# A change to a kernel

A Trainium2 kernel in raw Bass. Each change is traced through the code before it is run; then its result is given, and at the end why.

## The inputs

From the reference program:

~~~python
D_MODEL = 1024
BATCH = 1
SEQ = 256
DEPTH = 2
GRID_W = 64
CTX_LEN = 256
N_MIXERS = 3
NORM_EPS = 1e-6
CHUNK = 64
GLA_HEADS = 4
GLA_KEY = D_MODEL // 2
GLA_VAL = D_MODEL
GLA_DK = GLA_KEY // GLA_HEADS
GLA_DV = GLA_VAL // GLA_HEADS
GLA_RANK = 16
GLA_GATE_NORM = 16.0
GLA_IN = 2 * GLA_KEY + 2 * GLA_VAL + 2 * GLA_RANK
RW_HEAD = 64
RW_HEADS = D_MODEL // RW_HEAD
RW_DECAY_LORA = 64
RW_A_LORA = 64
RW_G_LORA = 160
RW_GN_EPS = 64e-5
MB_INNER = 2 * D_MODEL
MB_HEADDIM = 64
MB_HEADS = MB_INNER // MB_HEADDIM
MB_GROUPS = 4
MB_HPG = MB_HEADS // MB_GROUPS
MB_STATE = 128
MB_BC = MB_GROUPS * MB_STATE
MB_CONV_W = 5
MB_CONV_CH = MB_INNER + 2 * MB_BC
MB_IN = 2 * MB_INNER + 2 * MB_BC + 2 * MB_HEADS
D_FF = 2816
N_EXPERTS = 8
TOP_K = 2
D_FF_EXPERT = 3584
N_GLA = len(range(0, DEPTH, N_MIXERS))
N_RWKV = len(range(1, DEPTH, N_MIXERS))
N_MAMBA = len(range(2, DEPTH, N_MIXERS))
N_DENSE = len(range(0, DEPTH, 2))
N_MOE = len(range(1, DEPTH, 2))
~~~

The reference program's inputs, by name, type and shape:

~~~text
x: float32 [1, 256, 1024]
c: float32 [1, 1024]
ctx: float32 [1, 256, 1024]
c_ctx: float32 [1024]
mod_w: float32 [2, 1024, 6144]
mod_b: float32 [2, 6144]
norm_g: float32 [2, 4, 1024]
gla_w_in: float32 [1, 1024, 3104]
gla_w_g2: float32 [1, 2, 16, 512]
gla_b_g: float32 [1, 2, 512]
gla_norm_g: float32 [1, 256]
gla_w_out: float32 [1, 1024, 1024]
rw_mu: float32 [1, 6, 1024]
rw_w_rkv: float32 [1, 3, 1024, 1024]
rw_w_o: float32 [1, 1024, 1024]
rw_w0: float32 [1, 2, 1024]
rw_w1: float32 [1, 2, 1024, 64]
rw_w2: float32 [1, 2, 64, 1024]
rw_a0: float32 [1, 2, 1024]
rw_a1: float32 [1, 2, 1024, 64]
rw_a2: float32 [1, 2, 64, 1024]
rw_g1: float32 [1, 1024, 160]
rw_g2: float32 [1, 160, 1024]
rw_k_k: float32 [1, 1024]
rw_k_a: float32 [1, 1024]
rw_r_k: float32 [1, 16, 64]
rw_ln_g: float32 [1, 1024]
rw_ln_b: float32 [1, 1024]
mb_w_in: float32 [0, 1024, 5184]
mb_conv_w: float32 [0, 5, 3072]
mb_conv_b: float32 [0, 3072]
mb_dt_bias: float32 [0, 2, 32]
mb_a_log: float32 [0, 2, 32]
mb_d: float32 [0, 32]
mb_norm_g: float32 [0, 2048]
mb_w_out: float32 [0, 2048, 1024]
ff_w_gu: float32 [1, 1024, 5632]
ff_w_d: float32 [1, 2816, 1024]
moe_router: float32 [1, 1024, 8]
moe_w_gu: float32 [1, 8, 1024, 7168]
moe_w_d: float32 [1, 8, 3584, 1024]
~~~

## The kernel

This version passes the check below. Parts that the changes do not touch are left out, as marked.

~~~python
import concourse.bass as bass
from concourse import mybir
from contextlib import ExitStack
import itertools
import numpy as np
F32 = mybir.dt.float32
ALU = mybir.AluOpType
ACT = mybir.ActivationFunctionType
AX = mybir.AxisListType
P = 128
D = 1024
KT = D // P
SEG = 256
# ... lines 14 to 68 left out
NE, FE = 8, 3584
# ... lines 70 to 102 left out
def hybrid_backbone(nc, A, out):
    ctx = ExitStack()
    with ctx:
# ... lines 106 to 112 left out
        ring_arena = sb("ring_arena", RING * SLOT + ARENA)
# ... lines 114 to 118 left out
        ident = sb("ident", P)
        ones = sb("ones", P)
# ... lines 121 to 128 left out
        ps = [banks[:, 512 * i:512 * i + 512] for i in range(8)]
        def at(off, *dims):
            n = 1
            for d in dims:
                n *= d
            assert off + n <= ARENA, (off, n)
            v = arena[:, off:off + n]
            if len(dims) == 2:
                return v.rearrange("p (a b) -> p a b", a=dims[0])
            if len(dims) == 3:
                return v.rearrange("p (a b c) -> p a b c", a=dims[0], b=dims[1])
            return v
# ... lines 141 to 199 left out
        KAM = at(31968, HP)
        def by_pair(v):
            return v.rearrange("p (a b) -> p a b", a=HP)
        scan_tiles = [by_pair(arena[:, 18432 + 512 * n:18432 + 512 * n + 512]) for n in range(22) if not 8 <= n < 12]
        scan_tiles += [by_pair(ring[:, 512 * n:512 * n + 512]) for n in range(RING * SLOT // 512)]
        def double(n):
            return ring[:, 512 * n:512 * n + 1024].rearrange("p (a b) -> p a b", a=HP)
        WORK = []
        ring_tiles, arena_tiles = scan_tiles[18:], scan_tiles[:18]
        RING_NAMES = ("S", "SL", "TT6", "S5")
        ARENA_NAMES = ("Bt0", "Bt1", "Kt", "Lak", "Mrb", "Mrk", "W", "SA", "R")
        for d in range(2):
            WORK.append({name: double(8 * d + 2 * n) for n, name in enumerate(("AI0", "AI1", "Z0", "ZT"))})
            WORK[d].update(zip(RING_NAMES, ring_tiles[16 + d::2]))
            WORK[d].update(zip(ARENA_NAMES, arena_tiles[d::2]))
            WORK[d]["ST"] = X[:, :, CH * d:CH * d + CH]
        V_TOK = [by_pair(std[:, :]), by_pair(rstd[:, :])] + [X[:, :, CH * (2 + n):CH * (2 + n) + CH] for n in range(2)]
        U1 = sqn[:, :].rearrange("p (c a b) -> p c a b", c=SC, a=HP)
        E3 = [at(25088, SC, HP, CH), at(28416, SC, HP, CH)]
        GW2A, GW2B = at(4096, D), at(5120, D)
        HEAD_SUM = chunk_reset[:, 0:HP * 2 * HP].rearrange("p (a b) -> p a b", a=HP)
        HEAD_SPREAD = at(6144, HP, P)
        HEAD_STD, HEAD_RSTD = at(7168, SEG), at(7424, SEG)
        O3 = at(8192, KT, SEG)
        H3 = at(2048, KT, SEG)
        HTM = at(4096, 2, D)
        XG = at(6144, KT, CAP)
        HX = at(7040, FE // P, CAP)
        SX = at(10176, GT_N, CAP)
        YS = at(10960, D)
        HID_TM = at(10176, BLOCK)
        PG = at(11984, 2, CAP)
        PW = at(12208, 2, CAP)
        PWT = at(12432, SEG)
        YA = at(12688, 2, D)
        GAIN_ROW, GAIN_DIAG = [std[:, :], rstd[:, :]], at(7040, KT, P)
# ... lines 236 to 241 stand in the diff
        TRI = at(15216, NE, NE)
        SLOTS = at(15280, P)
        BEFORE = at(15408, P)
        MX = at(15536, 2)
        OT = at(2048, 2, D)
        OVER, BELOW, COUNT = (masks2[:, 16 * n:16 * n + MORE_PARTS] for n in range(3))
        EXPERT = masks2[:, 48:48 + MORE_PARTS].bitcast(mybir.dt.int32)
        COUNTS, SORT_KEY, RANK, ORDER, CAP_ROW, EXCESS, PLACE_ROW = (at(8704 + NE * n, NE) for n in range(7))
        SORT_GT, SORT_EQ, HOT, HOT_TMP = (at(8768 + NE * NE * n, NE, NE) for n in range(4))
        RK_SORTED, CMB_EXPERT = at(9024, 2, NE), at(9040, 2, NE)
        more_i = masks2[:, 64:64 + 2 * MORE_ITEMS + 1].bitcast(mybir.dt.int32)
        MORE_ON, MORE_PART = masks2[:, 96:96 + MORE_ITEMS], masks2[:, 112:112 + MORE_ITEMS]
        PICK = masks2[:, 128:128 + MORE_ITEMS * MORE_PARTS].rearrange("p (a b) -> p a b", a=MORE_ITEMS)
        def unit_places(w_o):
            places = [at(off, UNIT_SLOT) for off in (0, 17664, 19712, 25856, 27904)]
            places += [ring[:, SLOT * (c % RING):SLOT * (c % RING) + SLOT] for c in (w_o + 4, w_o + 5)]
            places += [at(29952, UNIT_SLOT)]
            places += [ring[:, SLOT * (c % RING):SLOT * (c % RING) + SLOT] for c in range(w_o, w_o + 4)]
            places += [at(off, UNIT_SLOT) for off in (21760, 23808, 2048)] + [sqn[:, :]]
            return places + [x_stream[:, UNIT_SLOT * i:UNIT_SLOT * i + UNIT_SLOT] for i in range(2)]
        AFTER_GATE, AFTER_W_O, AFTER_TURN, AFTER_RES = 7, 8, 14, 16
        def unit_number(n, kind, u):
            return UNITS * n + PLACE_IN_NEED[kind, u]
        def unit_view(kind, u, i):
            cols = 2 * GCOLS if kind == "gu" else 2 * D
            return unit_slots[i][:, 0:cols].rearrange("p (k n) -> p k n", k=2)
        def unit_slot(n, kind, u, first):
            return (unit_number(n, kind, u) if first else PLACE_IN_NEED[kind, u]) % UNIT_RING
        def unit_landed(n, kind, u, first):
            place = PLACE_IN_NEED[kind, u]
            if first:
                number = unit_number(n, kind, u)
                return 16 * (landed_before[number % UNIT_RING] + number // UNIT_RING + 1)
            per_item = len(range(place % UNIT_RING, UNITS, UNIT_RING))
            before = len(range(place % UNIT_RING, UNITS * NE, UNIT_RING)) - per_item * NE
            before += landed_before[place % UNIT_RING]
# ... lines 278 to 280 left out
        S = {n: sem(n) for n in (
            "x_in ctx_in x_norm vec_in small_in consts zeroed "
            "ff_mm x_t x_t_out vec_t vec_out csil csil_zero mod_mm mod_copy mod_sel mod_add mod_out "
            "sq_ready sq_used std_ready nt_ready h_ready post_done "
# ... lines 285 to 289 left out
            "h_tm h_tm_out rt_in logits ex_out sel pos route pg xg xg_out sil hid_tm hid_t hh pwt pwt_out yd_out sc sc_out res_t res_out gain_diag gain_mm gain_out fin_ss fin_ms fin_std unit_used "
# ... lines 291 to 342 left out
        def by_chunk(bank):
            return bank[:, 0:SEG].rearrange("p (c t) -> p c t", c=SC)
# ... lines 345 to 372 left out
        chunks, frees, first = [], [], {}
# ... lines 374 to 386 left out
        for name, col, r, at_pj, tiles in (("gla_v", 1024, 1, 13, 4), ("gla_r", 2048, 2, 33, 2)):
            for i, v in enumerate(cols256(w_in_gla[:, col:col + 1024], 4)):
                stream(f"{name}{i}", [v], "pj", at_pj + tiles * i, tiles)
                stream(f"mod{r}_{i}", mod_rounds(0, r)[2 * i:2 * i + 2], "mod_mm", 8 * r + 2 * i, 1)
# ... lines 391 to 397 left out
        for half in range(2):
            for i in range(10):
                stream(f"ff_d{half}_{i}", ffd_views[i:i + 1], "ffd", 10 * half + i, 1)
# ... lines 401 to 449 left out
        def _(sp):
# ... lines 451 to 491 left out
            def slot_given_up(i):
# ... lines 493 to 496 left out
                elif i == AFTER_TURN:
                    sp.wait_ge(S["h_tm"], 4)
# ... lines 499 to 525 left out
        def _(pool):
            g = nc.gpsimd
            n = [0]
            def link(ins):
                n[0] += 1
                ins.then_inc(S["p_chain"], 1)
                pool.wait_ge(S["p_chain"], n[0])
            g.memset(csil[0][:, :, :], 0.0).then_inc(S["csil_zero"], 1)
            link(g.memset(ident[:, :], 0.0))
            g.affine_select(out=ident[:, :], in_=ident[:, :], compare_op=ALU.not_equal, fill=1.0, base=0,
                            pattern=[[-1, P]], channel_multiplier=1).then_inc(S["consts"], 1)
            g.memset(ones[:, :], 1.0).then_inc(S["consts"], 1)
# ... lines 538 to 596 left out
                pool.wait_ge(dv_s[d], DVS.scanned(0))
            pool.dma_start(LG1[:, :, :], A["rw_g1"][0].rearrange("(k p) n -> p k n", p=P)).then_inc(S["rw_small"], 16)
            pool.wait_ge(S["sums"], 4 * SC)
            link(g.memset(HEAD_SUM[:, :, :], 1.0))
            for r in range(2):
                half = HEAD_SUM[CH * r:CH * r + CH, :, :]
                g.affine_select(out=half, in_=half, compare_op=ALU.is_equal, fill=0.0, base=-r,
                                pattern=[[-2, HP], [1, 2 * HP]], channel_multiplier=0).then_inc(S["head_sets"], 1)
            for d in range(2):
                pool.wait_ge(pe_s[d], all_scanned)
                pool.wait_ge(dv_s[d], DVS.scanned(1))
            pool.dma_start(GW2A[:, :], A["rw_g2"][0, 0:P, :]).then_inc(S["rw_small"], 16)
            pool.dma_start(GW2B[0:GRK - P, :], A["rw_g2"][0, P:GRK, :]).then_inc(S["rw_small"], 16)
            pool.dma_start(RT[:, :, :], A["moe_router"][0].rearrange("(k p) n -> p k n", p=P)).then_inc(S["rt_in"], 16)
            spread = HEAD_SPREAD[0:2 * HP, :, :].rearrange("p a (r c) -> p a r c", r=2)
            link(g.memset(HEAD_SPREAD[0:2 * HP, :, :], 1.0))
            g.affine_select(out=spread, in_=spread, compare_op=ALU.is_equal, fill=0.0, base=0,
                            pattern=[[-2, HP], [-1, 2], [0, CH]], channel_multiplier=1).then_inc(S["head_sets"], 1)
            pool.wait_ge(S["post_done"], 4 * KT)
            link(g.memset(TRI[:, :, :], 1.0))
            link(g.memset(BEFORE[:, :], 1.0))
            link(g.memset(YA[:, :, :], 0.0))
            link(g.memset(PWT[:, :], 0.0))
            g.affine_select(out=TRI[:, :, :], in_=TRI[:, :, :], compare_op=ALU.is_gt, fill=0.0, base=0,
                            pattern=[[1, NE], [-1, NE]], channel_multiplier=0).then_inc(S["consts"], 1)
            g.affine_select(out=BEFORE[:, :], in_=BEFORE[:, :], compare_op=ALU.is_gt, fill=0.0, base=0,
                            pattern=[[1, P]], channel_multiplier=-1).then_inc(S["consts"], 1)
            g.iota(SLOTS[:, :], pattern=[[1, P]], base=0, channel_multiplier=0, allow_small_or_imprecise_dtypes=True).then_inc(S["consts"], 1)
            for e in range(NE):
                g.memset(PLACE_ROW[:, e:e + 1], float(PLACES[e]))
                ins = g.memset(CAP_ROW[:, e:e + 1], float(CAPS[e]))
            ins.then_inc(S["consts"], 1)
        @block.tensor
        def _(pe):
            T = nc.tensor
            def stat(n, k, width, bank=7):
# ... lines 633 to 638 stand in the diff
            pe.wait_ge(S["consts"], 6)
            pe.wait_ge(S["vec_in"], 16 * sum(len(p) for p in PACKS))
            for n, pack in enumerate(PACKS):
                rows = sum(r for _, r in pack)
                T.transpose(ps[6][:, n * P:n * P + rows], packs[0:rows, n, :], ident[0:rows, 0:rows]).then_inc(S["vec_t"], 1)
            for name in ("ctx_in", "x_in"):
                pe.wait_ge(S[name], 16)
            def turn_x(k):
                if k >= 6:
                    pe.wait_ge(S["x_t_out"], k - 5)
                for t in range(4):
                    ins = T.transpose(ps[k % 6][:, t * P:t * P + P], x_tm[:, t, k * P:k * P + P], ident[:, :])
                ins.then_inc(S["x_t"], 1)
            def turn_x_hat(k):
                pe.wait_ge(S["x_norm"], 10)
                n = KT + k
                if n < KT + 6:
                    pe.wait_ge(S["x_t_out"], n - 5)
                else:
                    pe.wait_ge(S["nt_ready"], n - KT - 5)
                for t in range(4):
                    ins = T.transpose(ps[n % 6][:, t * P:t * P + P], x_hat[:, t, k * P:k * P + P], ident[:, :])
                ins.then_inc(S["x_t"], 1)
            def mod_step(r, k, bank):
                if r in (1, 2, 5):
                    cid = first[f"mod{r}_{k // 2}"] + k % 2
                else:
                    cid = first[f"mod4_{k}"] if r == 4 else first[f"mod{r}"] + k
                arrived(pe, cid)
                w = slot(cid, 4)
                for j in range(4):
                    ins = T.matmul(bank[32 * j:32 * j + 32, :], csil[0 if r < 3 else 1 if r == 3 else 2][:, k, :], w[:, j, :],
                                   start=(k == 0), stop=(k == KT - 1))
                ins.then_inc(S["mod_mm"], 1)
            def mod_select(r, bank):
                pe.wait_ge(S["mod_copy"], r + 1)
                pick = ident[:, :].rearrange("p (j b) -> p j b", b=32)[:, :, 0:2]
                for c in range(4):
                    ins = T.matmul(bank[:, 0:32].rearrange("p (j c s) -> p j c s", j=4, c=4)[:, :, c, :],
# ... lines 678 to 716 left out
            project(first["gla_k"], H, TOK, 2, first_k=lambda k: pe.wait_ge(S["h_ready"], k + 1))
# ... lines 718 to 731 left out
            def keys_by_token(d):
                pe.wait_ge(S["gla_prep_v"], 5 * d + 5)
                for t in range(4):
# ... lines 735 to 737 left out
                    for h in range(GH):
                        ins = T.transpose(ps[6 + n % 2][:, h * P:h * P + P], E[:, h, t * P:t * P + P], ident[:, :])
# ... lines 740 to 768 left out
            def head_sums(h):
                for vt in range(2):
                    pe.wait_ge(S["fn_sq"], 2 * h + vt + 1)
                    T.matmul(head_sum_bank(h)[:, :], ones[:, :], sq[:, vt * TOK:vt * TOK + TOK],
                             start=(vt == 0), stop=(vt == 1)).then_inc(S["fn_ss"], 1)
            for h in range(GH):
# ... lines 775 to 786 left out
                for vt in range(2):
                    for t in range(4):
                        T.matmul(ps[2 + vt][:, t * P:t * P + P], V[:, t, h * GDV + vt * P:h * GDV + vt * P + P],
                                 ATT[:, h % 2, t * P:t * P + P], start=(t == 0), stop=False, skip_group_check=True)
                for i in range(NCH):
# ... lines 792 to 804 left out
                    if i >= 1:
                        for d in range(2):
# ... lines 807 to 809 left out
                            for vt in range(2):
                                ins = T.matmul(ps[2 + vt][:, c * CH:c * CH + CH], ST[:, d, vt * P:vt * P + P],
                                               QD[d][:, h, c * CH:c * CH + CH], start=False,
                                               stop=(i == NCH - 1 and d == 1), skip_group_check=True)
# ... lines 814 to 829 left out
            def ff_product(name, q, bank, lhs, rhs, fresh, each=None):
                for k in range(4):
                    if each:
                        each(k)
                    ins = T.matmul(ff_bank(bank, q), lhs[:, k, :], rhs[:, k, :], start=(fresh and k == 0), stop=(k == 3),
                                   skip_group_check=True)
# ... lines 836 to 844 left out
            for q in range(FQ):
# ... lines 846 to 852 left out
                ff_product("p1", q, "b", quarter(q, 0, 0), H2[:, 0:4, 0:SEG], True,
                           None if q else lambda k: pe.wait_ge(S["h_ready"], KT + k + 1))
                ff_product("p2", q, "a", quarter(q, 0, 1), H2[:, 4:8, 0:SEG], True,
                           None if q else lambda k: pe.wait_ge(S["h_ready"], KT + k + 5))
# ... lines 857 to 873 left out
            for half in range(2):
                for i in range(last + 1):
                    cid = first[f"ff_d{half}_{i}"]
                    arrived(pe, cid)
                    w = slot(cid, 2)
                    for j in range(KT):
                        cols = slice(SEG * (j % 2), SEG * (j % 2) + SEG)
                        for k in range(2):
                            ins = T.matmul(ps[4 * half + j // 2][:, cols], w[:, k, j * P:j * P + P],
                                           HID[:, 2 * i + k, tok_cols(half)], start=(i == 0 and k == 0 and j % 2 == 0),
                                           stop=(i == last and k == 1), skip_group_check=True)
# ... lines 885 to 950 left out
            def heads(d, half, lhs, rhs, cross, first=True, last=True):
                bank = scan_banks(d, half)
                for p in range(HP):
                    for r in range(2):
                        x = rhs[rows[r], p, :]
                        ins = T.matmul(bank[rows[1 - r if cross and p >= HP // 2 else r], p, 0:x.shape[-1]],
                                       lhs[rows[r], p, :], x, start=first and p % (HP // 2) == 0, stop=last,
                                       skip_group_check=True)
# ... lines 959 to 1057 left out
            def gate(p):
                T.matmul(gate_bank(p), GW2A[:, p * P:p * P + P], G1[:, :], start=True, stop=False, skip_group_check=True)
                T.matmul(gate_bank(p), GW2B[0:GRK - P, p * P:p * P + P], G2, start=False, stop=True,
                         skip_group_check=True).then_inc(S["gate_mm"], 1)
# ... lines 1062 to 1064 left out
                pe.wait_ge(S["u_ready"], p + 1)
                T.matmul(in_chunks(bonus_bank(p)), HEAD_ONES[:, :], U1[:, :, p, :], start=True, stop=True).then_inc(S["b_mm"], 1)
            pe.wait_ge(S["head_sets"], 2)
            pe.wait_ge(S["mean_sub"], 2)
            for p in range(HP):
                pe.wait_ge(S["var_sq"], p + 1)
                T.matmul(ps[2][0:2 * HP, 0:SEG], HEAD_SUM[:, p, :], sq[:, SEG * (p % 4):SEG * (p % 4) + SEG],
                         start=(p == 0), stop=(p == HP - 1)).then_inc(S["var_mm"], 1)
            pe.wait_ge(S["rw_small"], 16 * 3)
            pe.wait_ge(S["mean_sub"], HP)
            pe.wait_ge(S["b_out"], HP)
            for p in range(6):
                if p == 4:
                    pe.wait_ge(S["var_std"], 1)
                gate(p)
            pe.wait_ge(S["head_sets"], 3)
            pe.wait_ge(S["var_rcp"], 1)
            for p in range(HP):
                T.matmul(spread_bank(p), HEAD_SPREAD[0:2 * HP, p, :], HEAD_RSTD[0:2 * HP, :], start=True,
                         stop=True).then_inc(S["spread"], 1)
            assert tile[0] % 6 == 3
            for i in range(4):
                arrived(pe, first["rw_o"] + i)
                w = slot(first["rw_o"] + i, KT)
                for j in range(2):
                    b = next_bank()
                    if 2 * i + j >= 2:
                        stat(7, 2 * i + j - 2, SEG)
                    for k in range(KT):
                        if i + j == 0:
                            pe.wait_ge(S["o_in"], k + 1)
                            if k == 2:
                                gate(6)
                                gate(7)
                        ins = T.matmul(by_chunk(b), w[:, k, j * P:j * P + P], YY[:, :, k, :],
                                       start=(k == 0), stop=(k == KT - 1))
                    ins.then_inc(S["pj"], 1)
# ... lines 1102 to 1107 stand in the diff
                for k in range(4 * (q % 2), 4 * (q % 2) + 4):
# ... lines 1109 to 1128 stand in the diff
            T.matmul(ps[5][:, NE:2 * NE], ones[:, :], SEL[:, 0, :], start=True, stop=False)
            T.matmul(ps[5][:, NE:2 * NE], BEFORE[:, :], SEL[:, 1, :], start=False, stop=True)
# ... lines 1131 to 1141 stand in the diff
                    pe.wait_ge(S["pwt_out"], n)
                    pe.wait_ge(S["sc_out"], 4 * n)
                else:
                    pe.wait_ge(S["sc_out"], 4 * n + q - 1)
                t, h = q // 2, q % 2
                rows = slots_at(h, cap)
                T.matmul(ps[4 + h][:, :], PWT[rows, t * P:t * P + P], YS[rows, 512 * h:512 * h + 512],
                         start=True, stop=True).then_inc(S["sc"], 1)
            def turned_products(half, kp, w):
                for kk in range(2):
                    for h in range(2):
                        ins = T.matmul(ps[2 * half][slots_at(h, CH), 0:BLOCK], XG[:, 2 * kp + kk, 0:CH],
                                       w[:, kk, BLOCK * h:BLOCK * h + BLOCK], start=(kp == 0 and kk == 0),
                                       stop=(kp == 3 and kk == 1), skip_group_check=True)
                return ins
            def turn_back(n, g):
                pe.wait_ge(S["hid_tm"], light_groups(n) + g + 1)
                tiles = list(turned_tiles())
                half = len(tiles) // 2
                for c, h, col, rows in [x for ab in zip(tiles[:half], tiles[half:]) for x in ab]:
                    ins = T.matmul(turned_at(c, h)[rows, :], HID_TM[slots_at(h, CH), col:col + rows.stop - rows.start],
                                   ident[slots_at(h, CH), slots_at(h, CH)], start=True, stop=True, skip_group_check=True)
                ins.then_inc(S["hid_t"], 1)
            def item(n, first, cap=CAP, cap_before=CAP):
                pe.wait_ge(S["pg"], 4 * n + 2)
                pe.wait_ge(S["pwt_out"], n)
                pe.wait_ge(S["sc_out"], 4 * n if first else 4 * n + 4)
                for q in range(2):
                    for k in range(4 * q, 4 * q + 4):
                        for t in range(2):
                            ins = T.matmul(ps[4 + q][:, (k % 4) * CAP:(k % 4) * CAP + cap], HTM[:, t, k * P:k * P + P],
                                           PG[:, t, 0:cap], start=(t == 0), stop=(t == 1))
# ... lines 1174 to 1182 stand in the diff
                        i = unit_slot(n, "wd", u, first)
                        pe.wait_ge(unit_in[i], unit_landed(n, "wd", u, first))
                        pe.wait_ge(S["hh"], 2 * GROUPS * n + 2 * g + 2)
                        w = unit_view("wd", u, i)
                        for k in range(2):
                            for h in range(2):
                                ins = T.matmul(ps[6 + h][slots_at(h, cap), :], HX[:, 2 * u + k, 0:cap], w[:, k, 512 * h:512 * h + 512],
                                               start=(u == 0 and k == 0), stop=(u == WD_UNITS - 1 and k == 1))
                        ins.then_inc(S["unit_used"], 1)
                for g in range(GROUPS):
                    for half in range(2):
                        if half and g:
                            down_units(g - 1)
                        pe.wait_ge(S["sil" if half == 0 else "hh"], 2 * GROUPS * n + 2 * g)
                        for kp in range(4):
                            u = 8 * g + 4 * half + kp
                            i = unit_slot(n, "gu", u, first)
                            pe.wait_ge(unit_in[i], unit_landed(n, "gu", u, first))
                            if g == 0 and half == 0 and kp % 2 == 0:
                                pe.wait_ge(S["xg_out"], 2 * n + kp // 2 + 1)
                            w = unit_view("gu", u, i)
                            if light:
                                ins = turned_products(half, kp, w)
                            for c, kk in [(c, kk) for c in range(0 if light else GT_N) for kk in range(2)]:
                                bank = ps[2 * half + c // 4]
                                for h in range(2):
                                    ins = T.matmul(bank[CH * h:CH * h + CH, (c % 4) * CAP:(c % 4) * CAP + cap],
                                                   w[:, kk, c * P + CH * h:c * P + CH * h + CH], XG[:, 2 * kp + kk, 0:cap],
                                                   start=(kp == 0 and kk == 0 and c % 4 == 0), stop=(kp == 3 and kk == 1),
                                                   skip_group_check=True)
                            ins.then_inc(S["unit_used"], 1)
                            if light and g and u % 8 == 0:
                                turn_back(n, g - 1)
                    if first:
                        scatter(n, g, cap_before)
                pe.wait_ge(S["sc_out"], 4 * n + 3)
                pe.wait_ge(S["pg"], 4 * n + 4)
                for t in range(2):
                    ins = T.transpose(ps[4][0:cap, t * P:t * P + P], PW[:, t, 0:cap], ident[:, :])
                    if cap == CH:
                        ins = T.matmul(ps[4][slots_at(1, cap), t * P:t * P + P], PW[:, t, 0:cap], ident[:, :],
                                       start=True, stop=True, skip_group_check=True)
# ... lines 1225 to 1236 left out
        def _(act):
            C = nc.scalar
            n_link = [0]
            def link(ins):
                n_link[0] += 1
                ins.then_inc(S["s_chain"], 1)
                act.wait_ge(S["s_chain"], n_link[0])
# ... lines 1244 to 1250 left out
            def root(n, width, bank=7):
                act.wait_ge(S["sq_used"], KT * n)
                C.activation(std[:, 0:width], ps[bank][:, 0:width], ACT.Sqrt, scale=1.0 / D, bias=EPS).then_inc(S["std_ready"], 1)
            def norm_stats(n, src, width, posts=None, bank=7):
# ... lines 1255 to 1258 left out
                root(n, width, bank)
            def modulate(m, dst, layer, sub, segs, src=None):
                for k in range(KT):
# ... lines 1262 to 1266 left out
                    ins.then_inc(S["h_ready"], 1)
# ... lines 1268 to 1277 left out
            for k in range(KT):
                act.wait_ge(S["x_t"], k + 1)
                C.copy(X[:, k, :], ps[k % 6][:, :]).then_inc(S["x_t_out"], 1)
# ... lines 1281 to 1325 left out
            for h in range(GH):
                act.wait_ge(S["sinter"], 2 * (NCH - 1) * (h + 1))
                for vt in range(2):
                    C.copy(Y1[:, 2 * h + vt, :], ps[2 + vt][:, :]).then_inc(S["y_out"], 1)
# ... lines 1330 to 1343 left out
            def ff_keep(n, q, after, reader):
# ... lines 1345 to 1347 left out
                C.copy(ff_kept(n, q), ff_bank("b", q)).then_inc(S["ff_sil"], 1)
# ... lines 1349 to 1352 left out
            act.wait_ge(S["h_ready"], 2 * KT)
# ... lines 1354 to 1366 left out
            def down_half(half, n):
                for b in range(4):
                    act.wait_ge(S["ffo"], 4 * half + b + 1)
                    C.copy(O2[half][:, 2 * b:2 * b + 2, :],
# ... lines 1371 to 1389 left out
            def segment(sg):
# ... lines 1391 to 1432 left out
                if sg:
# ... lines 1434 to 1437 left out
                    C.copy(mod_rows[5], ps[6][:, :]).then_inc(S["mod_copy"], 1)
# ... lines 1439 to 1442 left out
            def scan(lat, i):
                w = WORK
                g = SC * lat + i
                def level_out(l):
                    for d in range(2):
                        act.wait_ge(zv_s[d], ZVS.value(lat, i, f"S{l + 1}" if l < 4 else "S5b"))
                        half = slice(0 if l < 4 else CH, 2 * CH)
                        C.copy(w[d]["ZT"][:, :, half], scan_banks(d, 0)[:, :, half]).then_inc(za_s[d], 1)
                level_out(0)
                for d in range(2):
                    act.wait_ge(pe_s[d], PES.value(lat, i, "PK"))
                    C.copy(w[d]["Kt"], scan_banks(d, 1)[:, :, CH:2 * CH]).then_inc(ac_s[d], 1)
                level_out(1)
                if i < 2:
                    for d in range(2):
                        act.wait_ge(S["vt"], 4 * lat + 2 * i + d + 1)
                        C.copy(V_TOK[i if d == 0 else SC - 1 - i], scan_banks(d, 1)[:, :, 0:CH]).then_inc(S["vt_out"], 1)
# ... lines 1460 to 1469 left out
                for d in range(2):
                    act.wait_ge(pe_s[d], PES.value(lat, i, "SA"))
                    C.copy(w[d]["SA"], scan_banks(d, 1)[:, :, 0:CH]).then_inc(ac_s[d], 1)
                if i < SC - 1:
                    removal_turned(g + 1)
            def removal_turned(g):
                for d in range(2):
                    act.wait_ge(zv_s[d], ZVS.value(g // SC, g % SC, "Z0a"))
                    C.copy(WORK[d][f"Bt{g % 2}"], scan_banks(d, 0)[:, :, CH:2 * CH]).then_inc(bt_act[d], 1)
            def identities():
                for d in range(2):
                    C.copy(WORK[d]["AI0"][:, :, CH:2 * CH], EYES).then_inc(S["ident_a"], 1)
                for d in range(2):
                    C.copy(WORK[d]["Z0"][:, :, CH:2 * CH], EYES).then_inc(S["ident_z"], 1)
                for d in range(2):
                    C.activation(WORK[d]["S5"], EYES, ACT.Copy, scale=-1.0).then_inc(S["ident_z"], 1)
                for d in range(2):
                    C.copy(WORK[d]["AI1"][:, :, CH:2 * CH], EYES).then_inc(S["ident_z"], 1)
            for sg in range(2):
                segment(sg)
                identities()
                removal_turned(SC * sg)
                for i in range(SC):
                    scan(sg, i)
                for d in range(2):
                    act.wait_ge(dv_s[d], DVS.scanned(sg))
            for p in range(HP):
                act.wait_ge(S["mean_sub"], p + 1)
                act.wait_ge(S["b_mm"], HP)
                if p >= 4:
                    act.wait_ge(S["var_mm"], p - 3)
                C.activation(in_chunks(sq[:, SEG * (p % 4):SEG * (p % 4) + SEG]), pairs(YY, p), ACT.Square).then_inc(S["var_sq"], 1)
            act.wait_ge(S["var_mm"], HP)
            C.activation(HEAD_STD[0:2 * HP, :], ps[2][0:2 * HP, 0:SEG], ACT.Sqrt, scale=1.0 / CH, bias=64e-5).then_inc(S["var_std"], 1)
            for p in range(HP):
                act.wait_ge(S["b_out"], p + 1)
                col = VEC["rw_ln_b"] + p
                C.activation(pairs(VT, p), pairs(VT, p), ACT.Identity, bias=vecs[:, col:col + 1]).then_inc(S["ln_b"], 1)
            for k in range(KT):
                empty(O3[:, k, :], width=SEG)
                act.wait_ge(S["pj_out"], tile[0])
                square(7, k, O3[:, k, :], SEG)
            root(7, SEG)
            norm_stats(8, X[:, :, tok_cols(1)], SEG, 3 * KT)
            modulate(4, H3, 1, 1, (1,))
            for n in range(4):
                act.wait_ge(S["h_tm"], n + 1)
                C.copy(HTM[:, n // 2, 512 * (n % 2):512 * (n % 2) + 512], ps[6 + n % 2][:, :]).then_inc(S["h_tm_out"], 1)
            act.wait_ge(S["sel"], 1)
            C.activation(EXL[:, :, :], EXL[:, :, :], ACT.Exp).then_inc(S["ex_out"], 1)
            for q in range(4):
                t, h = q // 2, q % 2
# ... lines 1522 to 1530 stand in the diff
                    rows = slice(0, P) if whole else slots_at(h, CAPS[max(n - 1, 0)])
                    C.copy(YS[rows, 512 * h:512 * h + 512], ps[6 + h][rows, :]).then_inc(S["yd_out"], 1)
            def slots(bank, tiles, cap):
                return bank[:, 0:tiles * CAP].rearrange("p (a b) -> p a b", a=tiles)[:, :, 0:cap]
            def item(n, first, cap):
# ... lines 1536 to 1541 stand in the diff
                    if first and cap == CH:
                        C.activation(HID_TM, ps[0][:, 0:BLOCK], ACT.Silu).then_inc(S["sil"], 2)
                        continue
                    C.activation(SX[:, 0:4, 0:cap], slots(ps[0], 4, cap), ACT.Silu).then_inc(S["sil"], 1)
                    C.activation(SX[:, 4:7, 0:cap], slots(ps[1], 3, cap), ACT.Silu).then_inc(S["sil"], 1)
                act.wait_ge(S["pwt"], n + 1)
                rows = slice(0, P if cap == CH else cap)
                C.copy(PWT[rows, :], ps[4][rows, 0:SEG]).then_inc(S["pwt_out"], 1)
            for n in range(NE):
                down_out(n, False)
                item(n, True, CAPS[n])
            def more(x, n):
                down_out(n, True)
                item(n, False, CAP)
            items = second_items(act, more)
            down_out(items, True)
            for t in range(2):
                for h in range(2):
                    act.wait_ge(S["sc_out"], 4 * items + 2 * t + h + 1)
                    C.activation(ntmp[:, 512 * h:512 * h + 512], YA[:, t, 512 * h:512 * h + 512], ACT.Square,
                                 scale=D ** -0.5, accum_out=SS[:, t, h:h + 1]).then_inc(S["fin_ss"], 1)
                    act.wait_ge(S["fin_ss"], 2 * t + h + 1)
            for t in range(2):
                act.wait_ge(S["fin_ms"], t + 1)
                C.activation(FIN_STD[:, t:t + 1], MEAN_SQ[:, t:t + 1], ACT.Sqrt, bias=EPS).then_inc(S["fin_std"], 1)
        @block.vector
        def _(dve):
            Vv = nc.vector
            n_link = [0]
            def link(ins):
                n_link[0] += 1
                ins.then_inc(S["v_chain"], 1)
                dve.wait_ge(S["v_chain"], n_link[0])
            def get_rstd(n, width, ready="std_ready"):
                dve.wait_ge(S[ready], n)
                link(Vv.reciprocal(rstd[:, 0:width], std[:, 0:width]))
            def normalise(n, m, src, width):
                get_rstd(n, width)
                for k in range(KT):
                    if KT * m + k >= 2:
                        dve.wait_ge(S["h_ready"], KT * m + k - 1)
# ... lines 1583 to 1607 left out
            def mod_copy(r, bank):
                dve.wait_ge(S["mod_mm"], KT * (r + 1))
                Vv.tensor_copy(mod_rows[r], bank[:, :]).then_inc(S["mod_copy"], 1)
            def add_bias(r, bank):
                dve.wait_ge(S["mod_sel"], r + 1)
                b = VEC["mod_b"] + 16 * r
                Vv.tensor_tensor(mods[:, 32 * r:32 * r + 32].rearrange("p (j s) -> p j s", s=2),
                                 bank[:, 0:32].rearrange("p (j s) -> p j s", s=2),
# ... lines 1616 to 1631 left out
            for n in range(3):
                rows = sum(r for _, r in PACKS[n])
# ... lines 1634 to 1752 left out
            def summed(name, q, i, j, bank, kept, after, keep_name):
                dve.wait_ge(S["ff_mm"], FF_PE[after, q])
                dve.wait_ge(S["ff_sil"], FF_ACT[keep_name, q])
                signed(name, q, ff_out(HID if q % 2 else SIL, q, i, j), ff_bank(bank, q), ff_kept(kept, q), ALU.add)
# ... lines 1757 to 1763 left out
            dve.wait_ge(S["h_ready"], 2 * KT)
# ... lines 1765 to 1819 left out
            def segment(sg):
                if sg == 0:
                    normalise(4, 2, X[:, :, tok_cols(0)], SEG)
                dve.wait_ge(S["h_ready"], KT * (3 + sg))
# ... lines 1824 to 1944 left out
                Vv.tensor_tensor(w["S"], src, over(LM[l][d]), ALU.mult).then_inc(zv_s[d], 1)
# ... lines 1946 to 2014 left out
                if sg:
                    fronts(1)
                dve.wait_ge(S["pj_out"], PROJ_END[sg])
                dve.wait_ge(S["keys_b"], 4 * (sg + 1))
                if sg:
                    for d in range(2):
                        reading(d, SC)
                if sg:
                    for p in range(HP):
                        u, k = U1[:, :, p, :], VEC["rw_r_k"] + p
                        Vv.scalar_tensor_tensor(u, u, vecs[:, k:k + 1], RR[:, :, p, :], ALU.mult, ALU.mult).then_inc(S["u_ready"], 1)
                start(SC * sg)
                if sg:
                    link(Vv.memset(YY[:, :, :, :], 0.0))
                for i in range(SC):
                    scan(sg, i)
            for d in range(2):
                dve.wait_ge(dv_s[d], DVS.scanned(1))
            for p in range(HP):
                dve.wait_ge(S["mean_mm"], 2 * (p // 2) + 2)
                Vv.scalar_tensor_tensor(YY[:, :, p, :], in_chunks(mean_bank(p)), -1.0 / CH, YY[:, :, p, :],
                                        ALU.mult, ALU.add).then_inc(S["mean_sub"], 1)
            for p in range(HP):
                dve.wait_ge(S["b_mm"], 2 * (p // 2) + 2)
                Vv.tensor_tensor(VT[:, :, p, :], VT[:, :, p, :], in_chunks(bonus_bank(p)), ALU.mult).then_inc(S["b_out"], 1)
            dve.wait_ge(S["var_std"], 1)
            Vv.reciprocal(HEAD_RSTD[0:2 * HP, :], HEAD_STD[0:2 * HP, :]).then_inc(S["var_rcp"], 1)
            for p in range(HP):
                y, gc = YY[:, :, p, :], VEC["rw_ln_g"] + p
                dve.wait_ge(S["spread"], 2 * (p // 2) + 2)
                link(Vv.scalar_tensor_tensor(y, y, vecs[:, gc:gc + 1], in_chunks(spread_bank(p)), ALU.mult, ALU.mult))
                dve.wait_ge(S["ln_b"], p + 1)
                link(Vv.tensor_tensor(y, y, VT[:, :, p, :], ALU.add))
                dve.wait_ge(S["gate_mm"], 2 * (p // 2) + 2)
                Vv.tensor_tensor(y, y, in_chunks(gate_bank(p)), ALU.mult).then_inc(S["o_in"], 1)
            post(7, O3, SEG, 1, 0, (1,))
            normalise(8, 4, X[:, :, tok_cols(1)], SEG)
# ... lines 2052 to 2059 stand in the diff
                link(Vv.tensor_tensor(GT[:, t, :, :], other, mine, ALU.is_gt))
                link(Vv.tensor_tensor(EQ[:, t, :, :], other, mine, ALU.is_equal))
                link(Vv.tensor_tensor(EQ[:, t, :, :], EQ[:, t, :, :], TRI[:, :, :], ALU.mult))
                link(Vv.tensor_tensor(GT[:, t, :, :], GT[:, t, :, :], EQ[:, t, :, :], ALU.add))
                link(Vv.reduce_sum(SEL[:, t, :], GT[:, t, :, :], axis=AX.X))
                link(Vv.reduce_max(MX[:, t:t + 1], LOG[:, t, :], axis=AX.X))
            for t in range(2):
                ins = Vv.tensor_scalar(EXL[:, t, :], LOG[:, t, :], MX[:, t:t + 1], None, ALU.subtract)
            ins.then_inc(S["sel"], 1)
            Vv.tensor_scalar(SEL[:, :, :], SEL[:, :, :], 1.5, None, ALU.is_lt).then_inc(S["sel"], 1)
            dve.wait_ge(S["pos"], 1)
            link(Vv.scalar_tensor_tensor(RK0[:, :, :], ps[5][:, 0:2 * NE].rearrange("p (a b) -> p a b", a=2), 1.0,
                                         SEL[:, :, :], ALU.add, ALU.mult))
            link(Vv.tensor_scalar(RK[:, :, 0:1], RK0[:, :, 0:1], -1.0, None, ALU.add))
            link(Vv.tensor_copy(COUNTS, ps[5][:, 2 * NE:3 * NE]))
            def gather_slots(pos, cap):
                for t in range(2):
                    Vv.tensor_scalar(PG[:, t, 0:cap], SLOTS[:, 0:cap], pos[t], None, ALU.is_equal).then_inc(S["pg"], 1)
            def scatter_slots(pos, wt, cap):
                for t in range(2):
                    Vv.tensor_scalar(PW[:, t, 0:cap], SLOTS[:, 0:cap], pos[t], wt[t], ALU.is_equal, ALU.mult).then_inc(S["pg"], 1)
            def slots_of(pos, wt, cap):
                gather_slots(pos, cap)
                scatter_slots(pos, wt, cap)
            gather_slots([RK[:, t, 0:1] for t in range(2)], CAPS[0])
            dve.wait_ge(S["ex_out"], 1)
            link(Vv.tensor_tensor(EXL[:, :, :], SEL[:, :, :], EXL[:, :, :], ALU.mult))
            link(Vv.reduce_sum(MX[:, :], EXL[:, :, :], axis=AX.X))
            link(Vv.reciprocal(MX[:, :], MX[:, :]))
            link(Vv.tensor_tensor(CMB_EXPERT[:, :, :], EXL[:, :, :], MX[:, :].unsqueeze(2).to_broadcast([P, 2, NE]), ALU.mult))
            scatter_slots([RK[:, t, 0:1] for t in range(2)], [CMB_EXPERT[:, t, 0:1] for t in range(2)], CAPS[0])
            by_rank, by_expert = PLACE_ROW.unsqueeze(2).to_broadcast([P, NE, NE]), SLOTS[:, 0:NE].unsqueeze(1).to_broadcast([P, NE, NE])
            def sorted_by_rank(dst, v):
                link(Vv.tensor_tensor(HOT_TMP, HOT, v, ALU.mult))
                link(Vv.reduce_sum(dst, HOT_TMP, axis=AX.X))
            link(Vv.tensor_copy(SORT_KEY, COUNTS))
            link(Vv.memset(SORT_KEY[:, 0:1], 2.0 * SEG))
# ... lines 2097 to 2177 left out
            dve.wait_ge(S["gain_out"], 2)
            dve.wait_ge(S["res_out"], 4)
            def gained(q):
                cols = slice(512 * (q % 2), 512 * (q % 2) + 512)
                dve.wait_ge(S["sc_out"], 4 * items + q + 1)
                link(Vv.tensor_tensor(HTM[:, q // 2, cols], YA[:, q // 2, cols], GAIN_ROW[q % 2], ALU.mult))
# ... lines 2184 to 2225 left out
~~~

## The check

Each version is built for the chip and then run in the instruction-level simulator with its race detector on. The run must end, and the outputs must be finite and agree with the reference within bounds. A version can fail by a data race, a semaphore race, a deadlock, NaN or inf, wrong values, a read of memory that it has not written, or a refusal by the build. The simulator fills memory that was never written with NaN and refuses most reads of bytes that still belong to an earlier tile.

## Change 1, to the kernel above

~~~diff
--- before.py
+++ after.py
@@ -236,6 +236,7 @@
         X_TM = at(15600, 2, 4, SEG)
         SS, MEAN_SQ, FIN_STD, FIN_RSTD = at(15552, 2, 2), at(15560, 2), at(15568, 2), at(15576, 2)
         RT = at(14736, KT, NE)
+        LOG_T = at(9472, SEG)[0:NE, :]
         LOG, SEL, EXL, RK0 = (at(14800 + 16 * n, 2, NE) for n in range(4))
         CMB, RK = (at(14864 + 16 * PARTS * n, 2, PARTS * NE) for n in range(2))
         GT, EQ = at(14960, 2, NE, NE), at(15088, 2, NE, NE)
@@ -633,6 +634,9 @@
                 pe.wait_ge(S["sq_ready"], KT * (n - 1) + k + 1)
                 T.matmul(ps[bank][:, 0:width], ones[:, :], sq[:, (k % 2) * TOK:(k % 2) * TOK + width],
                          start=(k == 0), stop=(k == KT - 1)).then_inc(S["sq_used"], 1)
+            def spin(bank, n):
+                for _ in range(n):
+                    T.matmul(bank[:, 0:P], ident[:, :], ident[:, :], start=True, stop=True, skip_group_check=True)
             def norm_stats(n, width):
                 for k in range(KT):
                     stat(n, k, width)
@@ -1102,6 +1106,7 @@
             stat(7, 6, SEG)
             stat(7, 7, SEG)
             pe.wait_ge(S["pj_out"], tile[0])
+            spin(ps[0], 12)
             norm_stats(8, SEG)
             pe.wait_ge(S["post_done"], 4 * KT)
             for q in range(4):
@@ -1109,20 +1114,27 @@
                     ins = T.transpose(ps[q][:, (k % 4) * P:(k % 4) * P + P],
                                       X[:, k, SEG + q // 2 * P:SEG + q // 2 * P + P], ident[:, :])
                 ins.then_inc(S["res_t"], 1)
-            pe.wait_ge(S["h_ready"], 5 * KT)
+            def turn_tokens(t, k):
+                return T.transpose(ps[6 + k // 4][:, (k % 4) * P:(k % 4) * P + P], H3[:, k, t * P:t * P + P], ident[:, :])
+            spin(ps[5], 7)
             pe.wait_ge(S["consts"], 10)
             pe.wait_ge(S["rt_in"], 16)
+            for k in range(KT):
+                pe.wait_ge(S["h_ready"], 4 * KT + k + 1)
+                ins = T.matmul(ps[4][0:NE, 0:SEG], RT[:, k, :], H3[:, k, :], start=(k == 0), stop=(k == KT - 1))
+                if k == KT - 1:
+                    ins.then_inc(S["logits"], 1)
+                ins = turn_tokens(0, k)
+                if k % 4 == 3:
+                    ins.then_inc(S["h_tm"], 1)
+            pe.wait_ge(S["logits"], 2)
             for t in range(2):
-                for k in range(KT):
-                    ins = T.matmul(ps[4][:, t * NE:t * NE + NE], H3[:, k, t * P:t * P + P], RT[:, k, :],
-                                   start=(k == 0), stop=(k == KT - 1))
+                ins = T.transpose(ps[5][:, t * NE:t * NE + NE], LOG_T[:, t * P:t * P + P], ident[0:NE, 0:NE])
             ins.then_inc(S["logits"], 1)
-            for q in range(4):
-                if q >= 2:
-                    pe.wait_ge(S["h_tm_out"], q - 1)
-                for k in range(4 * (q % 2), 4 * (q % 2) + 4):
-                    ins = T.transpose(ps[6 + q % 2][:, (k % 4) * P:(k % 4) * P + P],
-                                      H3[:, k, q // 2 * P:q // 2 * P + P], ident[:, :])
+            for half in range(2):
+                pe.wait_ge(S["h_tm_out"], half + 1)
+                for k in range(4 * half, 4 * half + 4):
+                    ins = turn_tokens(1, k)
                 ins.then_inc(S["h_tm"], 1)
             pe.wait_ge(S["sel"], 2)
             T.matmul(ps[5][:, 0:NE], BEFORE[:, :], SEL[:, 0, :], start=True, stop=True)
@@ -1131,11 +1143,13 @@
             for t in range(2):
                 ins = T.matmul(ps[5][:, 2 * NE:3 * NE], ones[:, :], SEL[:, t, :], start=(t == 0), stop=(t == 1))
             ins.then_inc(S["pos"], 1)
-            pe.wait_ge(S["gain_diag"], 1)
-            for h in range(2):
-                pe.wait_ge(S["h_tm_out"], h + 3)
-                T.matmul(ps[6 + h][:, :], ones[:, :], GAIN_DIAG[:, 4 * h:4 * h + 4, :],
-                         start=True, stop=True).then_inc(S["gain_mm"], 1)
+            pe.wait_ge(S["h_tm_out"], 4)
+            def gain_row():
+                pe.wait_ge(S["gain_diag"], 1)
+                pe.wait_ge(S["yd_out"], 2)
+                for h in range(2):
+                    T.matmul(ps[6 + h][:, :], ones[:, :], GAIN_DIAG[:, 4 * h:4 * h + 4, :],
+                             start=True, stop=True).then_inc(S["gain_mm"], 1)
             def scatter(n, q, cap):
                 if q < 2:
                     pe.wait_ge(S["yd_out"], 2 * n + 2)
@@ -1174,9 +1188,11 @@
                     ins.then_inc(S["xg"], 1)
                 light = first and cap == CH
                 if first and n == 0:
+                    gain_row()
                     pe.wait_ge(S["res_out"], 4)
-                    pe.wait_ge(S["gain_out"], 2)
                 def down_units(g):
+                    if first and n == 0 and g == 0:
+                        pe.wait_ge(S["gain_out"], 2)
                     if light and g == GROUPS - 1:
                         turn_back(n, g)
                     for u in GROUP_DOWN[g]:
@@ -1522,9 +1538,6 @@
                 act.wait_ge(S["res_t"], q + 1)
                 C.copy(X_TM[:, t, 2 * h:2 * h + 2, :],
                        ps[q][:, :].rearrange("p (k c) -> p k c", k=2)).then_inc(S["res_out"], 1)
-            for h in range(2):
-                act.wait_ge(S["gain_mm"], h + 1)
-                C.copy(GAIN_ROW[h], ps[6 + h][:, :]).then_inc(S["gain_out"], 1)
             def down_out(n, whole):
                 act.wait_ge(S["unit_used"], UNITS * n)
                 for h in range(2):
@@ -1536,6 +1549,9 @@
                 for q in range(2):
                     act.wait_ge(S["xg"], 2 * n + q + 1)
                     C.copy(XG[:, 4 * q:4 * q + 4, 0:cap], slots(ps[4 + q], 4, cap)).then_inc(S["xg_out"], 1)
+                for h in range(2 if first and n == 0 else 0):
+                    act.wait_ge(S["gain_mm"], h + 1)
+                    C.copy(GAIN_ROW[h], ps[6 + h][:, :]).then_inc(S["gain_out"], 1)
                 for g in range(GROUPS):
                     act.wait_ge(S["unit_used"], unit_done(n, "gu", 8 * g + 3))
                     act.wait_ge(S["hh"], 2 * GROUPS * n + 2 * g)
@@ -2052,8 +2068,10 @@
             Vv.tensor_tensor(GAIN_DIAG[:, :, :], ident[:, :].unsqueeze(1).to_broadcast([P, KT, P]),
                              gain[:, 112:128:2].unsqueeze(2).to_broadcast([P, KT, P]), ALU.mult).then_inc(S["gain_diag"], 1)
             dve.wait_ge(S["logits"], 1)
+            Vv.tensor_copy(LOG_T, ps[4][0:NE, 0:SEG]).then_inc(S["logits"], 1)
+            dve.wait_ge(S["logits"], 3)
             dve.wait_ge(S["consts"], 10)
-            link(Vv.tensor_copy(LOG[:, :, :], ps[4][:, 0:2 * NE].rearrange("p (a b) -> p a b", a=2)))
+            link(Vv.tensor_copy(LOG[:, :, :], ps[5][:, 0:2 * NE].rearrange("p (a b) -> p a b", a=2)))
             for t in range(2):
                 mine = LOG[:, t, :].unsqueeze(2).to_broadcast([P, NE, NE])
                 other = LOG[:, t, :].unsqueeze(1).to_broadcast([P, NE, NE])
~~~

### Trace

Step 1. Hunks, in order.
- Arena view `LOG_T = at(9472, SEG)[0:NE, :]`: columns 9472..9727, partitions 0..7.
- PE helper `spin(bank, n)`: identity matmuls into 128 columns of a bank.
- `spin(ps[0], 12)` between the `pj_out` wait and `norm_stats(8, SEG)`.
- `spin(ps[5], 7)`; the wait `h_ready >= 5*KT` becomes one wait per k; router logits are formed transposed in `ps[4][0:8, 0:256]`, interleaved with token turns into ps[6]/ps[7]; `logits` gains a handshake; two transposes go into ps[5].
- The gain matmuls move into `gain_row()`, with a `yd_out >= 2` wait; `h_tm_out >= 4` stays at the old place.
- In PE `item`, `gain_row()` is called for n=0 after the xg products; the `gain_out` wait moves into `down_units(0)`.
- On ACT the gain copies move from before `down_out` to after the `xg_out` copies of item 0.
- DVE copies ps[4] to `LOG_T`, increments `logits`, waits for 3, and reads LOG from ps[5].

Step 2. LOG_T's bytes. 9472..9728 lies in O3 (8192..10240, its k=5) and in HX. From 7040 to SX at 10176 there are 3136 = 28 × 112 columns, so CAP is 112 and HX covers LOG_T. Other neighbours: GAIN_DIAG 7040..8064; COUNTS to PLACE_ROW 8704..8760; the sort arrays 8768..9024; RK_SORTED and CMB_EXPERT 9024..9056. None touches it. The printed arena unit places are 0, 2048 and from 17664 up, so no weight load lands there.

Does O3 still have readers? `post(7, O3, ...)` precedes `normalise(8, ...)` on DVE, and ACT's squares of O3 precede `modulate(4, ...)`, whose `h_ready` the logits need. DVE's write follows `logits >= 1`, so O3 is dead by then. HX is written for item 0 after DVE has passed `dve.wait_ge(S["logits"], 3)`, which the LOG_T transposes raise. Both overlays are ordered.

Step 3. spin on ps[0]. Could a reader of that bank still run? `tile[0] % 6 == 3` at the start of rw_o puts eight tiles in banks 3,4,5,0,1,2,3,4. PE waits `pj_out` for the total, so ACT has emptied all of them. Gate and spread readers are upstream of `o_in`, waited to 8 in the first tile. The next user of ps[0] is PE's own res transpose, and matmuls complete in program order. `ident` is behind `consts >= 6`. Operands are fp32 128×128, output 128 columns in one bank: legal. `norm_stats(8)` accumulates in ps[7], whose `has_written` bits a start in bank 0 does not clear.

Step 4. spin on ps[5]. The last projection there is also within `pj_out`. Nobody reads the spin's values: the two transposes overwrite columns 0..15, the ones DVE copies into LOG, and the matmuls before `pos` overwrite columns 0..23 before DVE reads them.

Step 5. Logits loop. k=0: wait `h_ready >= 33`, matmul with stationary RT[:,0,:] (128×8) and moving H3[:,0,:] (128×256), output 8×256, start. It then turns H3[:,0,0:128] into ps[6] columns 0..127. k=3: wait 36, `h_tm`=1. k=4: wait 37, ps[7]. k=7: wait 40, stop, `logits`=1, then the turn gives `h_tm`=2. The instruction carrying `logits` is taken before `ins` is rebound, so both increments sit on the right instructions.

Do the interleaved starts break the accumulation? The Trainium skill's PSUM page says a start clears bits over its own bank and quadrants only; the turns are in banks 6 and 7, the sum in 4. It survives.

Is 4*KT+k+1 the right h_ready base? ACT issues `modulate(4, H3, ...)` as the fifth set, and DVE's `normalise(8, 4, ...)` waits `KT*m + k - 1` with m=4; the old wait was 40. Increments come one per k from ACT, a FIFO engine. The modulate body is partly left out, but `first_k=lambda k: pe.wait_ge(S["h_ready"], k + 1)` states the same unit.

Step 6. ps[7] held the norm 8 sum. Could a turn overwrite it before `root(8)` reads it? h_ready 37 needs DVE's normalised tile, which needs `std_ready` 8, which the root raises. Safe. While ACT copies ps[6] after `h_tm` 1, PE is in banks 4, 5 and 7; moreover ACT issues all of modulate before those copies, so PE's per-k waits cannot starve.

Second half: half=0 waits `h_tm_out >= 1`, writes ps[6], `h_tm`=3; half=1 waits 2, writes ps[7], `h_tm`=4. ACT's copy n=2 puts ps[6] in HTM[:,1,0:512], k 0..3 of t=1; matching. SP's release on `h_tm >= 4` comes after every H3 read, logits included, in PE order.

Step 7. The `logits` semaphore has increments from two engines. Can a wait be met by the wrong one? PE gives 1; DVE waits 1, copies, gives 2; PE waits 2, transposes, gives 3; DVE waits 3. Each increment needs the one before it, so there is a single order. No ambiguity remains.

The transpose reads LOG_T[:, t*128...] (8×128) with ident[0:8,0:8], output 128×8 at ps[5] columns 0..7 and 8..15. DVE rearranges them as (2, 8): t then expert, as LOG expects. PE meanwhile turns into 6 and 7, not ps[4] or ps[5] under DVE's read. PE's next ps[5] write waits `sel >= 2`, after the linked LOG copy; the next ps[4] write waits `pg`, later still.

Step 8. Gain moved. At n=0 ACT's `down_out(0, False)` waits `unit_used >= 0` and copies ps[6], ps[7] to YS. Formerly these held gain; now they hold the t=1 token turns. Are they complete and finite? ACT has already waited `h_tm` 3 and 4, so yes. Does the odd content reach an output? Scatter 0 multiplies it by PWT, which Pool cleared with `link(g.memset(PWT[:, :], 0.0))`; finite times zero is zero.

PE must not overwrite ps[6] during that copy: `pe.wait_ge(S["yd_out"], 2)` stands in front of the gain matmuls, and the two copies at n=0 give exactly 2.

Step 9. Deadlock by hand. ACT: yd_out 1, 2, then waits xg 1, 2, then gain_mm 1, 2. PE: xg 1, 2 (needs pg 2 and zero thresholds), then gain_diag 1 (DVE, ahead of its logits wait), yd_out 2, gain_mm 1, 2, res_out 4, then the groups with xg_out. `gain_out >= 2` is asked only in `down_units(0)`, reached at g=1, half=1, when ACT has gone through its gain copies before g=0's activation. No cycle appears.

Step 10. Who writes ps[6]/ps[7] between gain_mm and gain_out? Group products use banks 0..3 and scatter 4 and 5; down products wait. `turn_back` targets are left out, and it matters at n=0 only if CAPS[0] is 64. Even then its first call waits `hid_tm`, which needs ACT's Silu, issued after the gain copies. The activation's completion follows those copies on a FIFO queue.

Step 11. Longer lives. GAIN_DIAG (7040..8064) is under HX. HX of group 0 needs group products issued after the gain matmuls on PE, so the read is finished. GAIN_ROW is std/rstd: their norm 8 readers are done before h_ready 40, and the final readers wait `gain_out >= 2`. Left-out DVE lines between are unseen, but nothing printed there uses std or rstd.

Step 12. Weighing. No fault is met on the printed lines. The riskiest new access is the gain matmul's write of ps[6]/ps[7] while ACT drains them into YS; `pe.wait_ge(S["yd_out"], 2)` closes it. Next is LOG_T in O3/HX, closed by the `logits` chain. Remaining doubt lies in left-out lines. The forecast is that the run should end with agreeing values.

Verdict before the run: it passes the check (chance of passing: 88 in 100).

### Result

The version passed the check.

## Why change 1 passed

A near version failed with a data race:

~~~text
RaceCondition: Single-core race (core 0)
READ(ring_arena) without proper synchronization with prior op WRITE(ring_arena) which is Activation instruction #721, but this READ is only synchronized with Activation instructions through #720.
Prior Instruction I-17771 : ACT TensorCopy wait:S[h_tm]>=3 out=[dt.float32@ring_arena_set+17408:[[44288, 128], [1, 512]]] in=[dt.float32@banks_set+3072:[[4096, 128], [1, 512]]]  update:S[h_tm_out]++1
[cut]
~~~

From that version to this one:

~~~diff
--- before.py
+++ after.py
@@ -1144,4 +1144,5 @@
                 ins = T.matmul(ps[5][:, 2 * NE:3 * NE], ones[:, :], SEL[:, t, :], start=(t == 0), stop=(t == 1))
             ins.then_inc(S["pos"], 1)
+            pe.wait_ge(S["h_tm_out"], 4)
             def gain_row():
                 pe.wait_ge(S["gain_diag"], 1)
~~~

The place most easily broken is the hand-over of HTM. ACT fills it by four `C.copy(HTM[:, n // 2, ...` instructions; PE reads it in `item`: `HTM[:, t, k * P:k * P + P]`. Before the change, `pe.wait_ge(S["h_tm_out"], h + 3)` before the gain matmuls also covered these later reads. The change moves those matmuls behind item 0's gathering products, so that cover goes, and `pe.wait_ge(S["h_tm_out"], 4)` replaces it.

Without it PE has waited only for 2, in the `half` loop. `pg >= 2` does not help: DVE issues the gather masks before its `ex_out` wait, and item 0's `sc_out` and `pwt_out` thresholds are zero. `gain_row`'s `yd_out` wait comes after the products.

The near version lacks exactly this line. Its message names the copy with `wait:S[h_tm]>=3`, reading `banks_set+3072` (512 × 6, bank 6), as the unordered write, with the reader synchronised only through #720. The reader is cut; likely it is item 0's product with t=1. The deciding rule, from code and message, is that a read needs a wait covering the write's completion. Four copies give four increments, and ACT is strict FIFO.

On a chip. No chip run of this version is shown, and a pass in the simulator leaves that open.

The trace in hindsight. The forecast was right, but the trace never tested the risk that the near version shows. Step 1 notes "`h_tm_out >= 4` stays at the old place", and no later step asks which reads that wait covers; step 12 ranks ps[6]/ps[7] riskiest. Step 9 is false in "is asked only in `down_units(0)`": DVE also has `dve.wait_ge(S["gain_out"], 2)` before `gained`; the no-cycle finding stands. Steps 5 and 10 rested partly on left-out lines (modulate's body, `turn_back`'s targets). The pass settles their ordering for the simulator only.

To carry over. When a block that carries a wait is moved later on its engine, list the reads and writes that now run before it and check that each still has a wait covering the completion of the earlier access it must follow.
